# A change to a kernel

A Trainium2 kernel in raw Bass. Each change is traced through the code before it is run; then its result is given, and at the end why.

## The inputs

From the reference program:

~~~python
D_MODEL = 2048
BATCH = 1
SEQ = 256
DEPTH = 2
CHUNK = 64
N_META = 16
N_MIXERS = 2
N_S5_LAYERS = (DEPTH + 1) // 2
N_ATT_LAYERS = DEPTH // 2
EPS = 1e-6
S5_WIDTH = D_MODEL // 2
S5_GROUP = 16
S5_GROUPS = S5_WIDTH // S5_GROUP
S5_STATE = 64
DT_MIN = 1e-3
DT_MAX = 1e-1
HEAD_DIM = 64
N_HEADS = D_MODEL // HEAD_DIM
N_KV = N_HEADS // 8
GQA = N_HEADS // N_KV
Q_WIDTH = N_HEADS * HEAD_DIM
KV_WIDTH = N_KV * HEAD_DIM
WINDOW = 128
WINDOW_CHUNKS = WINDOW // CHUNK
REL_BUCKETS = 32
REL_MAX_DIST = 128
D_FF = 4 * D_MODEL
kernel_name = "hybrid_s5_swa_sink_streaming_trunk"
~~~

The reference program's inputs, by name, type and shape:

~~~text
x: float32 [1, 256, 2048]
meta_tokens: float32 [16, 2048]
norm_mix_gain: float32 [2, 2048]
norm_mlp_gain: float32 [2, 2048]
s5_w_in: float32 [1, 2048, 1024]
s5_log_dt: float32 [1, 64]
s5_a_re: float32 [1, 64, 64]
s5_a_im: float32 [1, 64, 64]
s5_b_re: float32 [1, 64, 64, 16]
s5_b_im: float32 [1, 64, 64, 16]
s5_c_re: float32 [1, 64, 16, 64]
s5_c_im: float32 [1, 64, 16, 64]
s5_d: float32 [1, 1024]
s5_w_glu: float32 [1, 1024, 1024]
s5_b_glu: float32 [1, 1024]
s5_w_out: float32 [1, 1024, 2048]
attn_w_qkv: float32 [1, 2048, 2560]
attn_q_gain: float32 [1, 64]
attn_k_gain: float32 [1, 64]
attn_sinks: float32 [1, 32]
attn_w_o: float32 [1, 2048, 2048]
rel_bias_table: float32 [32, 32]
mlp_w1: float32 [2, 2048, 8192]
mlp_w2: float32 [2, 8192, 2048]
~~~

## The kernel

This version passes the check below. Parts that the changes do not touch are left out, as marked.

~~~python
import math
from contextlib import ExitStack
import numpy as np
import concourse.bass as bass
from concourse import mybir
F32, F32R, I32 = mybir.dt.float32, mybir.dt.float32r, mybir.dt.int32
ACT, ALU, AX = mybir.ActivationFunctionType, mybir.AluOpType, mybir.AxisListType
D, NMETA, SEQ = 2048, 16, 256
L = NMETA + SEQ
KT = D // 128
EPS = 1e-6
WIDTH, GROUPS, GCH, STATE = D // 2, 64, 16, 64
CT = WIDTH // 128
PAIRS = GROUPS // 2
CHUNKS = L // 2
# ... lines 16 to 18 left out
KEYS = 2 * CHUNK + NMETA
MH = NMETA // 2
WIN = slice(MH, MH + 2 * CHUNK)
BLOCK = CHUNK + NMETA
# ... lines 23 to 44 left out
V_GAIN, V_D, V_BGLU, V_QG, V_KG, NVEC = 0, 64, 72, 80, 81, 82
REL0 = L - 1
# ... lines 47 to 67 left out
def trunk(nc, x, meta, g_mix, g_mlp, w_in, log_dt, a_re, a_im, b_re, b_im, c_re, c_im, d_skip,
          w_glu, b_glu, w_out, w_qkv, q_gain, k_gain, sinks, w_o, rel_table, w1, w2,
          consts, onehot, out):
    ctx = ExitStack()
    sems = {}
    def sem(name):
        if name not in sems:
            sems[name] = ctx.enter_context(nc.semaphore(name))
        return sems[name]
    def sb(name, shape, dt=F32):
        return ctx.enter_context(nc.sbuf_tensor(name, shape, dt))
    def at(offset, name, shape, dt=F32):
        with ExitStack() as st:
            if offset:
                st.enter_context(nc.sbuf_tensor(f"below_{name}", [128, offset // 4], F32))
            return st.enter_context(nc.sbuf_tensor(name, shape, dt))
# ... lines 84 to 86 left out
    def twice(table, i):
        return view(table[:, 4 * i:4 * i + 4, :], BOTH)
    def by_pair(t):
        if not isinstance(t, bass.AP):
            t = t[:, :, :]
        return t.rearrange("p k (a c) -> p k a c", a=4)
    def view(ap, dims):
        return bass.AP(ap.tensor, ap.offset, [list(ap.ap[0])] + [list(d) for d in dims])
    with ctx:
        h = sb("h", [128, KT, L])
        raw = sb("raw", [128, RING, 2, 512])
        cst = sb("cst", [128, 6, 128])
        vecs = sb("vecs", [128, NVEC])
        hbglu = sb("hbglu", [128, 8])
        sinkb = sb("sinkb", [128, NH])
        var = sb("var", [128, L])
        rs0 = sb("rs0", [128, L])
        rstd = sb("rstd", [128, L])
# ... lines 105 to 107 left out
        acc = ctx.enter_context(nc.psum_tensor("acc", [128, 8, 512], F32))
        ident, ones, block64 = cst[:, 0, :], cst[:, 1, :], cst[:, 2, :]
        mask2, mask32 = cst[:, 3, :], cst[:, 4, :]
        steps, mask8, mask16 = cst[:, 5, 0:25], cst[:, 5, 32:40], cst[:, 5, 40:56]
        HG, A0, AR, WS = 0, 34816, 52224, 139264
        whi = at(WS, "whi", [128, RING, 2, 512], F32R)
        wlo = at(WS + 16384, "wlo", [128, RING, 2, 512], F32R)
        hg_hi = at(HG, "hg_hi", [128, KT, L], F32R)
        hg_lo = at(HG + 17408, "hg_lo", [128, KT, L], F32R)
        a_hi = at(A0, "a_hi", [128, CT, L], F32R)
        a_lo = at(A0 + 8704, "a_lo", [128, CT, L], F32R)
        rbuf = at(AR, "rbuf", [128, 4, L])
        asq = at(AR + 4352, "asq", [128, 4, L])
        sqb = at(AR + 8704, "sqb", [128, 4, L])
        ssq = at(AR + 13056, "ssq", [128, 4, L])
        hg = at(HG, "hg", [128, KT, L])
        wb = at(HG + 17408, "wb", [128, CT, 2, 2, 128])
        gt = at(HG + 17408, "gt", [128, CT, 2, L], F32R)
        g_hi, g_lo = gt[:, :, 0, :], gt[:, :, 1, :]
        u = at(A0, "u", [128, CT, L])
        rot = at(A0 + 8704, "rot", [128, 2, 4 * CHUNKS])
        angs = at(AR + 69760, "angs", [128, PAIRS, 25])
        ms2 = at(A0 + 11904, "ms2", [128, D // 8])
        angr = at(AR + 61568, "angr", [128, PAIRS, 25])
        ca = at(AR, "ca", [128, 2, 2, CT, 128])
        craw = at(AR, "craw", [128, 2, 4, 128])
        braw = at(AR + 16384, "braw", [PAIRS, 2, 2 * STATE * GCH])
        bp = at(AR + 16384, "bp", [128, 2, 2, PAIRS * 32])
        zc = [at(AR + 16384 + 4352 * k, f"zc{k}", [128, 2, 4 * CHUNKS]) for k in range(2)]
        zs = [at(AR + 25088, "zs0", [128, 2, 4 * CHUNKS]), at(AR + 32768, "zs1", [128, 2, 4 * CHUNKS])]
        tb = at(AR + 29440, "tb", [128, 2, CHUNKS])
        thb = at(AR + 30528, "thb", [128, 2, CHUNKS])
        ghb = at(AR + 31616, "ghb", [128, 2, CHUNKS])
        btmp = at(AR + 32768, "btmp", [128, 2, PAIRS, GCH])
        z = [at(A0 + 13056, "z0", [128, 2, 4 * CHUNKS]), at(AR + 37120, "z1", [128, 2, 4 * CHUNKS])]
        dssq = at(AR + 37120, "dssq", [128, 3, 128])
        biast = at(AR + 38656, "biast", [NH, NREL])
        oh = at(AR + 40000, "oh", [32, NREL])
        tbl = at(AR + 41344, "tbl", [32, NH])
        decay = [at(AR + 41472 + 2176 * k, f"decay{k}", [128, 4 * CHUNKS]) for k in range(2)]
        prow = at(AR + 41472, "prow", [PAIRS, 3, 128])
        dtrow = at(AR + 43008, "dtrow", [PAIRS, 2])
        kd = at(AR + 45824, "kd", [128, 2, CT, 128])
        warm = at(AR + 45824, "warm", [128, 128])
        prm = at(AR + 54016, "prm", [128, 27, PAIRS])
        cc = at(AR + 57472, "cc", [128, 2, PAIRS, GCH])
        cw = [at(AR + 61568 + 4096 * k, f"cw{k}", [128, 2, PAIRS, GCH]) for k in range(2)]
        bc = [at(AR + 73856 + 4096 * k, f"bc{k}", [128, 2, PAIRS, GCH]) for k in range(2)]
        vrow = at(AR + 84368, "vrow", [NVEC, 128])
# ... lines 157 to 163 stand in the diff
        bias_m = at(AR + 34816, "bias_m", [128, 2, NH, NMETA])
        qn = at(AR + 38912, "qn", [128, 4, SEQ])
        kk = at(AR + 43008, "kk", [128, NKV, (NC + 1) * BLOCK + NMETA])
        qmean = at(AR + 49664, "qmean", [128, SEQ])
        nsink = at(AR + 51200, "nsink", [128, NH])
        pnw = at(AR + 53760, "pnw", [128, HEADS, 128])
        pnm = at(AR + 57856, "pnm", [128, HEADS, NMETA])
        ptw = at(AR + 58368, "ptw", [128, HEADS, 128])
        ptm = at(AR + 62464, "ptm", [128, 128])
        small = at(AR + 62976, "small", [128, 18, HEADS])
        qsq = at(AR + 63552, "qsq", [128, 4, SEQ])
        o_sb = at(AR + 67648, "o_sb", [128, KT, SEQ])
        vpad = at(AR + 67648, "vpad", [128, 2, NMETA + CHUNK + SEQ])
        vmd = at(AR + 70336, "vmd", [128, 2, HEADS, NMETA])
        ksq = at(AR, "ksq", [128, 2, L])
        kv_ = at(AR + 2176, "kv_", [128, 2, L])
        ky = at(AR + 4352, "ky", [128, 2, L])
        vw = at(A0, "vw", [128, NC, NKV, HD])
        vm = at(A0 + 4096, "vm", [128, NKV, HEADS, HD])
        kvb = at(A0 + 12288, "kvb", [128, 4, L])
        o_hi = at(HG, "o_hi", [128, KT, SEQ], F32R)
        o_lo = at(HG + 17408, "o_lo", [128, KT, SEQ], F32R)
        hg3 = at(AR + 17408, "hg3", [128, 2, KT, L], F32R)
        hg3_hi, hg3_lo = hg3[:, 0, :, :], hg3[:, 1, :, :]
        gained = [(hg_hi, hg_lo)] * 3 + [(hg3_hi, hg3_lo)]
        def y_of(i):
            return acc[:, 6 + i % 2, 0:L].rearrange("p (r c) -> p r c", r=2)
        out_rows = at(HG, "out_rows", [128, 2, D])
# ... lines 192 to 196 left out
        def load_half(sp, h0, i, src):
            if h0 >= RING:
                sp.wait_ge(sem("lo_split"), half(h0 - RING + 1, i))
            else:
                sp.wait_ge(sem("in_used"), N_IN - RING + h0 + 1)
            sp.dma_start(raw[:, h0 % RING, :, :], src).then_inc(s_raw[h0 % RING], 16)
        def split_hi(act, h0, i=None):
# ... lines 204 to 208 left out
            nc.scalar.activation(whi[:, k, :, :], raw[:, k, :, :], ACT.Copy).then_inc(sem("hi_split"), 1)
# ... lines 210 to 228 left out
        ALLT, REAL = slice(0, L), slice(NMETA, L)
# ... lines 230 to 236 left out
        def norm_act(act, k, g, cols, written):
            act.wait_ge(*written)
            for t in range(4 * g, 4 * g + 4):
                last = nc.scalar.activation(gained[k][0][:, t, cols], h[:, t, cols], ACT.Copy,
                                            scale=vecs[:, V_GAIN + 16 * k + t:V_GAIN + 16 * k + t + 1])
# ... lines 242 to 246 left out
        def norm_dve(dve, k, g, cols):
            dve.wait_ge(sem("hg_hi_ready"), 4 * (k - 1) + g + 1)
            for t in range(4 * g, 4 * g + 4):
                last = nc.vector.scalar_tensor_tensor(
                    out=gained[k][1][:, t, cols], in0=h[:, t, cols],
                    scalar=vecs[:, V_GAIN + 16 * k + t:V_GAIN + 16 * k + t + 1],
# ... lines 253 to 257 left out
        def norm_pe(pe, k, bank, cols):
            n = cols.stop - cols.start
            for g in range(4):
                pe.wait_ge(sem("ssq_ready"), 4 * (k - 1) + g + 1)
                m = nc.tensor.matmul(acc[:, bank, 0:n], ones, ssq[:, g, cols], start=g == 0, stop=g == 3)
# ... lines 263 to 272 left out
        def norm_var_dve(dve, k, cols):
            n = cols.stop - cols.start
            dve.wait_ge(sem("stat_ready"), k + 1)
            nc.vector.tensor_scalar(var[:, cols], acc[:, STAT_BANK[k], 0:n], 1.0 / D, EPS, ALU.mult,
# ... lines 277 to 309 left out
        def mm_wide(pe, h0, bset, kt, first, last):
            pe.wait_ge(sem("lo_split"), h0 + 1)
            k = h0 % RING
            for n in range(4):
                for t in range(2):
                    cols = slice(128 * n, 128 * n + 128)
                    nc.tensor.matmul(acc[:, 4 * bset + n, :], whi[:, k, t, cols], hg3[:, :, kt + t, REAL],
                                     start=first and t == 0, stop=False, skip_group_check=True)
                    m = nc.tensor.matmul(acc[:, 4 * bset + n, 0:SEQ], wlo[:, k, t, cols], hg3_hi[:, kt + t, REAL],
                                         start=False, stop=last and t == 1, skip_group_check=True)
            m.then_inc(sem("half_used"), 1)
        def mlp1_pe(pe, c):
            h0, g0 = H_MLP1 + 32 * c, G_MLP1 + 6 * c
            for g in range(2):
                def ready(j):
                    if c == 0 and g == 0 and j % 2 == 0:
                        pe.wait_ge(sem("hg_ready"), 8 + j // 2 + 1)
                    if c == 0 and g == 0 and j == 6:
                        pe.wait_ge(sem("group_out"), g0)
                        norm_pe(pe, 3, STAT_BANK[3], REAL)
# ... lines 330 to 335 left out
            for kk_, (g, j) in enumerate(W2_ORDER):
                bank = W2_BANK[g]
                if j == 0:
                    pe.wait_ge(sem("group_out"), g0 + 1 + g // 2)
                if j == 0 and c == 0:
                    for tb in range(2):
                        for t in range(4):
                            nc.tensor.matmul(acc[:, bank + tb, 128 * t:128 * t + 128],
                                             h[:, 4 * g + t, NMETA + 128 * tb:NMETA + 128 * tb + 128], ident,
# ... lines 345 to 349 left out
                for t in range(2):
                    for tb in range(2):
                        rows = slice(128 * tb, 128 * tb + 128)
                        for n, (xx, w) in enumerate(((a_hi, whi), (a_lo, whi), (a_hi, wlo))):
                            m = nc.tensor.matmul(acc[:, bank + tb, :], xx[:, 2 * j + t, rows], w[:, k, t, :],
# ... lines 355 to 357 left out
        def mlp_dve(dve, H, G, layer, c, i, cols, last_chunk):
# ... lines 359 to 367 left out
            for j in range(32):
                ends = ENDS[layer].get(j)
                if ends is not None:
# ... lines 371 to 374 left out
                    if ends < 2:
# ... lines 376 to 383 left out
                        nc.vector.scalar_tensor_tensor(
                            out=rbuf[:, :, 0:n], in0=src, scalar=0.0,
                            in1=view(rstd[:, cols], [[0, 4], [1, n]]),
# ... lines 387 to 405 left out
        def bias_load(eng, k):
            bd = bias_dram
            if k < 2:
                eng.dma_start(bias_w[64 * k:64 * k + 64, :, :],
                              bass.AP(bd.tensor, REL0 - 2 * CHUNK + 1,
                                      [[1, 64], [NREL, NH], [1, 128]])).then_inc(sem("bias_landed"), 16)
            else:
                pr, par = (k - 2) // 2, k % 2
                first = REL0 - NMETA - CHUNK * (2 * pr + par + 1) + 1
                eng.dma_start(bias_m[64 * par:64 * par + 64, pr, :, :],
                              bass.AP(bd.tensor, first, [[1, 64], [NREL, NH], [1, NMETA]])).then_inc(sem("bias_landed"), 16)
        def mlp_act(act, H, G, layer, c, i, cols, last_chunk):
            h0, g0 = (H + 32 * c, G + 6 * c) if i is None else (H, G)
            n = cols.stop - cols.start
            for j in range(32):
# ... lines 421 to 430 left out
                if ends in (0, 1):
                    cnt = 16 * layer + ends + (2 * c if i is None else 2 * i)
                    if layer:
# ... lines 434 to 436 left out
                        nc.scalar.activation(rbuf[:, :, 0:n], acc[:, low:low + 4, n:2 * n],
                                             ACT.Copy).then_inc(sem("low_part"), 1)
# ... lines 439 to 443 left out
                    nc.scalar.activation(a_hi[:, 4 * ends:4 * ends + 4, 0:n], asq[:, :, 0:n],
                                         ACT.Copy).then_inc(sem("a_hi_ready"), 1)
# ... lines 446 to 448 left out
        (ARE, AIM, LDT, DT, LRE, LIM, MAG, F1, SH, SN, BRE, NBIM, BIM, FRE, NFIM, FIM, AR2, NAI2, AI2, MAGT, FH, FL,
         T0, T1, T2, T3, T4) = range(27)
        ANGLE_PART = [slice(0, 8), slice(8, PAIRS)]
        def P(k):
            return prm[:, k, :]
        def raw_in(k, cols=256):
            return raw[:, k, :, :].rearrange("p t (a n) -> p (t a) n", n=cols)
        IN_BANK = [0, 1, 6, 7, 0, 1, 0, 1]
        def u_count(i):
            return max(i, 1)
        @block.sync
        def _(sp):
            sp.dma_start(prow[:, 0, :], a_re[0].rearrange("(q g) p -> q (g p)", g=2)).then_inc(sem("par_landed"), 16)
            sp.dma_start(prow[:, 1, :], a_im[0].rearrange("(q g) p -> q (g p)", g=2)).then_inc(sem("par_landed"), 16)
            sp.dma_start(dtrow[:, :], log_dt[0].rearrange("(q g) -> q g", g=2)).then_inc(sem("par_landed"), 16)
            def x_block(b):
                for tb in range(2):
                    sp.dma_start(xs[:, tb, 512 * b:512 * b + 512],
                                 x[0, 128 * tb:128 * tb + 128, 512 * b:512 * b + 512]).then_inc(sem(f"x_landed{b}"), 16)
            def in_weights(k):
                if k < RING:
                    src, dst = w_in[0][512 * k:512 * k + 512, 0:256], raw_in(k)
                else:
                    sp.wait_ge(sem("in_used"), k - RING + 1)
# ... lines 473 to 487 stand in the diff
            for k in range(3, N_IN):
                in_weights(k)
            def stream(h0, w, n_groups, halves, col0=0):
                for g in range(n_groups):
                    for j in range(halves):
                        src = w[256 * j:256 * j + 256, col0 + 512 * g:col0 + 512 * g + 512]
                        load_half(sp, h0 + halves * g + j, None, src.rearrange("(t p) n -> p t n", p=128))
            def stream_mlp(H, layer):
                with sp.Fori(0, 8) as c:
                    for g in range(2):
                        for j in range(8):
                            src = w1[layer, 256 * j:256 * j + 256, bass.ds(c * 1024 + 512 * g, 512)]
                            load_half(sp, H + 8 * g + j, c, src.rearrange("(t p) n -> p t n", p=128))
                    for k, (g, j) in enumerate(W2_ORDER if layer else [(g, j) for g in range(4) for j in range(4)]):
                        src = w2[layer, bass.ds(c * 1024 + 256 * j, 256), 512 * g:512 * g + 512]
                        load_half(sp, H + 16 + k, c, src.rearrange("(t p) n -> p t n", p=128))
            stream(H_GLU, w_glu[0], 2, 4)
            stream(H_OUT, w_out[0], 4, 4)
            stream_mlp(H_MLP0, 0)
            stream(H_QKV, w_qkv[0], 1, 8, D)
            stream(H_QKV + 8, w_qkv[0], 4, 8)
            for k, (g, j) in enumerate(WO_ORDER):
                src = w_o[0, 256 * j:256 * j + 256, 512 * g:512 * g + 512]
                load_half(sp, H_WO + k, None, src.rearrange("(t p) n -> p t n", p=128))
            stream_mlp(H_MLP1, 1)
            for g in range(4):
                sp.wait_ge(sem("group_out"), G_MLP1 + 44 + g + 1)
                sp.dma_start(out[0].rearrange("(b p) n -> p b n", p=128)[:, :, 512 * g:512 * g + 512],
                             out_rows[:, :, 512 * g:512 * g + 512]).then_inc(sem("out_landed"), 16)
            sp.wait_ge(sem("out_landed"), 4 * 16)
        @block.tensor
        def _(pe):
            tr = nc.tensor.transpose
            def warm_up(n):
                for _ in range(n):
                    nc.tensor.matmul(acc[:, 0, 0:128], warm[:, :], warm[:, :], start=True, stop=True)
            pe.wait_ge(sem("warm_ready"), 1)
            warm_up(4)
            pe.wait_ge(sem("ident_landed"), 16)
            pe.wait_ge(sem("dt_spread"), 1)
            for k in range(3):
                m = tr(acc[:, 6, PAIRS * k:PAIRS * (k + 1)], prow[:, k, :], ident[0:PAIRS, 0:PAIRS])
            m.then_inc(sem("par_tr"), 1)
# ... lines 531 to 549 stand in the diff
                for c in range(GCH):
                    m = tr(acc[:, 6 + part, PAIRS * c:PAIRS * (c + 1)], braw[:, part, c::GCH],
                           ident[0:PAIRS, 0:PAIRS])
                m.then_inc(sem("b_tr"), 1)
            def c_turn(part):
                pe.wait_ge(sem(f"c_landed{part}"), 16 * 8)
                pe.wait_ge(sem("x_out"), 8)
                for t in range(4):
# ... lines 558 to 563 stand in the diff
                    m = nc.tensor.matmul(acc[:, IN_BANK[n], 0:L], raw_in(k)[:, t, 128 * n:128 * n + 128],
                                         hg[:, 4 * k + t, :], start=k == 0 and t == 0, stop=k == 3 and t == 3)
                if n:
                    m.then_inc(sem("in_used"), 1)
            def in_half(k):
                i = k // 2
                if k == 4:
                    pe.wait_ge(sem("bc_ready"), 1)
                if k == 8:
                    pe.wait_ge(sem("kd_ready"), 1)
                if k in (12, 14):
                    pe.wait_ge(sem("u_out"), u_count(i - 2))
                pe.wait_ge(s_raw[k % RING], 16 * (k // RING + 1))
                for t in range(8):
                    m = nc.tensor.matmul(acc[:, IN_BANK[i], 0:L], raw_in(k % RING, 128)[:, t, :],
# ... lines 579 to 608 stand in the diff
            pe.wait_ge(sem("ssqc_ready"), 1)
            pe.wait_ge(sem("steps_landed"), 16)
            nc.tensor.matmul(acc[0:NMETA, 2, 0:2], mask16, ssqc[:, 4:6], start=True,
                             stop=True).then_inc(sem("meta_ssq"), 1)
            in_first(3, 1)
            in_half(4)
            def wb_turn(k):
                if k == 0:
                    pe.wait_ge(sem("sums_made"), 1)
                if k == 1:
                    pe.wait_ge(sem("rstd_out"), 1)
                    pe.wait_ge(sem("cc_out"), 2)
                if k >= 2:
                    pe.wait_ge(sem("wb_ready"), k - 1)
                pe.wait_ge(sem("bp_ready"), k // 2 + 1)
                for i in range(CT):
                    m = tr(acc[:, 2 + 2 * (k % 2) + i // 4, 128 * (i % 4):128 * (i % 4) + 128],
                           bp[:, k // 2, k % 2, 128 * i:128 * i + 128], ident)
                m.then_inc(sem("wb_tr"), 1)
            wb_turn(0)
            pe.wait_ge(sem("ones_made"), 1)
            pe.wait_ge(sem("dssq_ready"), 1)
            pe.wait_ge(sem("cc_out"), 1)
            for tb in range(2):
                nc.tensor.matmul(acc[:, 4, NMETA + 128 * tb:NMETA + 128 * tb + 128], ones, dssq[:, tb, :],
                                 start=True, stop=True, skip_group_check=True)
            nc.tensor.matmul(acc[:, 4, 0:NMETA], ones[0:NMETA, :], dssq[0:NMETA, 2, 0:NMETA], start=True, stop=True,
# ... lines 636 to 670 left out
            def s5_out(i):
                bank = 6 + i % 2
# ... lines 673 to 678 left out
                for r, power, s in ((0, 0, 0), (1, 1, 0), (1, 0, 1)):
                    nc.tensor.matmul(acc[:, bank, CHUNKS * r:CHUNKS * (r + 1)], kd[:, power, i, :],
# ... lines 681 to 685 left out
                for r in range(2):
                    for part, zz, k in ((0, zc, 0), (1, zc, 1), (1, zs, 0), (0, zs, 1)):
                        for a in range(4):
                            m = nc.tensor.matmul(
                                acc[32 * a:32 * a + 32, bank, CHUNKS * r + 1:CHUNKS * (r + 1)],
# ... lines 691 to 693 left out
            def glu_part(j, n0):
# ... lines 695 to 699 left out
                for n in range(n0, n0 + 2):
                    for t in range(2):
                        for p, (w, xx) in enumerate(((whi, g_hi), (whi, g_lo), (wlo, g_hi))):
                            m = nc.tensor.matmul(acc[:, n, 0:L], w[:, k, t, 128 * n:128 * n + 128], xx[:, 2 * j + t, :],
# ... lines 704 to 738 left out
            def kv_stats():
# ... lines 740 to 742 left out
                pe.wait_ge(sem("cst_landed"), 16)
                for t in range(2):
                    nc.tensor.matmul(acc[:, t, 0:L], block64, ksq[:, t, :], start=True, stop=True)
                    for c in range(NC):
                        tr(acc[:, 2 + t, 128 * c:128 * c + 128],
                           vpad[:, t, NMETA + CHUNK * c:NMETA + CHUNK * c + 128], ident)
                    m = tr(acc[:, t, 384:512], vmd[:, t, :, :].rearrange("p a b -> p (a b)"), ident)
# ... lines 750 to 758 left out
            def q_turn(n):
                pe.wait_ge(sem("q_mean"), n + 1)
                for pr in range(2):
                    m = tr(acc[:, 2, SEQ + 128 * pr:SEQ + 128 * pr + 128], qmean[:, 128 * pr:128 * pr + 128], ident)
                m.then_inc(sem("q_turned"), 1)
            def scores(s):
# ... lines 765 to 771 left out
                for t in range(4):
                    for par in range(2):
                        rows = slice(64 * par, 64 * par + 64)
                        bank, col = (4 + par, KEYS * t) if t < 3 else (6 + par, 2 * KEYS)
                        for cp in range(2):
                            c = 2 * pr + cp
                            keys = kk[rows, n, BLOCK * c:BLOCK * c + 2 * (BLOCK + MH)]
                            m = nc.tensor.matmul(
                                acc[64 * cp:64 * cp + 64, bank, col:col + KEYS].rearrange("p (b k) -> p b k", b=2),
# ... lines 781 to 784 left out
            def turn_probs(s):
# ... lines 786 to 791 left out
                for hh in range(HEADS):
                    tr(acc[:, 2 + hh // 4, 128 * (hh % 4):128 * (hh % 4) + 128], pnw[:, hh, :], ident)
                tr(acc[:, 6, 0:128], pnm[:, :, :].rearrange("p a b -> p (a b)"),
                   ident).then_inc(sem("t_ready"), 1)
# ... lines 796 to 826 left out
            for g in range(5):
# ... lines 828 to 848 left out
                for j in range(8):
# ... lines 850 to 855 left out
                    mm_half(pe, H_QKV + 8 * g + j, None, 4 if g == 1 else 0, hg_hi, hg_lo, 2 * j, REAL, j == 0, j == 7, True,
# ... lines 857 to 864 left out
                    if g == 0:
                        pe.wait_ge(sem("group_out"), G_WO)
                    if g == 1:
                        pe.wait_ge(sem("s_read"), 8)
                    if g == 2:
                        pe.wait_ge(sem("group_out"), G_WO + 1)
                if k == 0:
                    pe.wait_ge(sem("o_first"), 1)
                elif g == 0 and (j == 1 or j % 2 == 0):
                    pe.wait_ge(sem("o_ready"), j // 2 + 1)
                mm_half(pe, H_WO + k, None, WO_BANK[g], o_hi, o_lo, 2 * j, slice(0, SEQ), j == 0, j == 7, True,
                        (lambda: q_stat(3)) if k == 0 else None)
                if k < 8:
                    attend(3, k)
            for c in range(8):
                mlp1_pe(pe, c)
        @block.scalar
        def _(act):
            act.dma_start(cst[:, 0, :], consts[:, 0:128]).then_inc(sem("ident_landed"), 16)
            act.dma_start(vrow[0:KT, :], g_mix[0].rearrange("(a b) -> a b", b=128)).then_inc(sem("gain_landed"), 16)
            act.dma_start(cst[:, 5, 0:56], consts[:, 640:696]).then_inc(sem("steps_landed"), 16)
            act.wait_ge(sem("gain_tr"), 1)
            nc.scalar.activation(vecs[:, 0:KT], acc[:, 7, 0:KT], ACT.Copy).then_inc(sem("gain_out"), 1)
            act.wait_ge(sem("gain_out"), 1)
            def x_unit(n):
# ... lines 890 to 899 stand in the diff
                nc.scalar.activation(dst_half, src, ACT.Sin, scale=SIN_FULL / 2).then_inc(sem(done), 1)
            def spread(dst, src, ready, n, done):
                act.wait_ge(sem(ready), n)
                for g in range(2):
                    ps = slice(64 * g, 64 * g + 64)
                    op = nc.scalar.activation(dst[ps, :, :].rearrange("p k (q g c) -> p k q g c", g=2, c=GCH)[:, :, :, g, :],
                                              src[ps, :, :, :], ACT.Copy)
                op.then_inc(sem(done), 1)
            x_unit(0)
            x_unit(1)
            turns(P(F1), P(SH), P(SN), "turn_ready", "turn_sines")
            def squares(part):
                act.wait_ge(sem("sums_zero"), 1)
                for b in range(2):
                    cols = slice(1024 * part, 1024 * part + 1024)
                    op = nc.scalar.activation(xs[:, b, cols], xs[:, b, cols], ACT.Square,
# ... lines 916 to 929 stand in the diff
            squares(1).then_inc(sem("ssqc_ready"), 1)
            for part in range(2):
                act.wait_ge(sem("c_tr"), part + 1)
                nc.scalar.activation(cc[:, part, :, :], acc[:, 4 + part, :].rearrange("p (q c) -> p q c", c=GCH),
                                     ACT.Copy, scale=(1.0, -1.0)[part]).then_inc(sem("cc_out"), 1)
            act.wait_ge(sem("bp_zero"), 1)
            spread(bp[:, 0, :, :], bc[0], "bc_ready", 1, "bp_ready")
            act.wait_ge(sem("bp_zero"), 2)
            spread(bp[:, 1, :, :], bc[1], "bc_ready", 2, "bp_ready")
            act.wait_ge(sem("roots_ready"), 1)
            for b in range(2):
                nc.scalar.activation(dssq[:, b, :], ident, ACT.Copy, scale=roots[:, 1, b:b + 1])
            nc.scalar.activation(dssq[0:NMETA, 2, 0:NMETA], ident[0:NMETA, 0:NMETA], ACT.Copy,
                                 scale=roots[0:NMETA, 1, 2:3]).then_inc(sem("dssq_ready"), 1)
            def decays(i):
                if i == 0:
                    act.wait_ge(sem("ones_made"), 1)
                    act.wait_ge(sem("decay_zero"), 1)
                    act.wait_ge(sem("square_ready"), 1)
                if i >= 2:
                    act.wait_ge(sem("scan_ready"), i - 1)
                for a in range(4):
                    op = nc.scalar.activation(decay[i % 2][:, CHUNKS * a + 1:CHUNKS * (a + 1)], view(ones[:, 0:1], [[0, CHUNKS - 1]]), ACT.Copy,
                                              scale=prm[:, MAGT, 4 * i + a:4 * i + a + 1])
# ... lines 954 to 963 left out
            def wb_out(k):
                act.wait_ge(sem("wb_tr"), k + 1)
                b = 2 + 2 * (k % 2)
                nc.scalar.activation(wb[:, :, k // 2, k % 2, :],
                                     acc[:, b:b + 2, :].rearrange("p b (t n) -> p (b t) n", t=4),
                                     ACT.Copy).then_inc(sem("wb_ready"), 1)
            def responses_out():
                act.wait_ge(sem("kd_tr"), 1)
                act.wait_ge(sem("steps_landed"), 16)
                for g in range(2):
                    for q in range(4):
                        op = nc.scalar.activation(kd[:, :, :, 32 * q + 16 * g:32 * q + 16 * g + 16],
                                                  acc[:, 0:2, :].rearrange("p k (i q c) -> p k i q c", i=CT, c=GCH)[:, :, :, q, :],
                                                  ACT.Copy, scale=mask8[:, 2 * q + g:2 * q + g + 1])
# ... lines 978 to 992 left out
            for i in range(CT):
# ... lines 994 to 1007 left out
                nc.scalar.activation(view(g_hi[:, i, :], BY_CHUNK), ghb[:, :, :], ACT.Copy, scale=0.5).then_inc(sem("g_hi_ready"), 1)
# ... lines 1009 to 1011 left out
            for j in range(8):
                if j % 4 == 3:
# ... lines 1014 to 1017 left out
                    for n in range(4):
                        op = nc.scalar.activation(rbuf[:, n, :], acc[:, 4 * ((G_GLU + g) % 2) + n, 0:L], ACT.Tanh,
# ... lines 1020 to 1022 left out
                    for q in range(2):
                        act.wait_ge(*((sem("group_out"), G_GLU + g + 1) if q else (sem("gate_out"), g + 1)))
                        nc.scalar.activation(a_hi[:, 4 * g + 2 * q:4 * g + 2 * q + 2, :], rbuf[:, 2 * q:2 * q + 2, :], ACT.Copy,
# ... lines 1026 to 1056 left out
            def turned(s):
                act.wait_ge(sem("t_ready"), s + 1)
                nc.scalar.activation(ptw[:, :, :].rearrange("p h (c q) -> p (h c) q", q=CHUNK)[:, :, ::-1],
                                     acc[:, 2:4, :].rearrange("p b (t q) -> p (b t) q", q=CHUNK), ACT.Copy)
                nc.scalar.activation(ptm[:, :].rearrange("p (c q) -> p c q", q=CHUNK)[:, :, ::-1],
                                     acc[:, 6, 0:128].rearrange("p (c q) -> p c q", q=CHUNK),
                                     ACT.Copy).then_inc(sem("pt_ready"), 1)
            def out_rows(s):
                n, pr = s // 2, s % 2
                act.wait_ge(sem("o_made"), s + 1)
                nc.scalar.activation(o_sb[:, 4 * n:4 * n + 4, 128 * pr:128 * pr + 128],
                                     acc[:, 7, :].rearrange("p (t q) -> p t q", t=4), ACT.Copy).then_inc(sem("o_out"), 1)
            def out_hi(n):
                act.wait_ge(sem("o_out"), 2 * n + 2)
                if n == 0:
                    act.wait_ge(sem("half_used"), H_WO)
                    nc.scalar.activation(o_hi[:, 0:2, :], o_sb[:, 0:2, :], ACT.Copy).then_inc(sem("o_hi_first"), 1)
                rows = (slice(None), slice(4 * n if n else 2, 4 * n + 4))
                nc.scalar.activation(o_hi[rows], o_sb[rows], ACT.Copy).then_inc(sem("o_hi_ready"), 1)
            def attend(n, j):
                if j == 1:
                    exps(2 * n)
                if j == 4:
                    turned(2 * n)
                    exps(2 * n + 1)
                if j == 6:
                    out_rows(2 * n)
                    turned(2 * n + 1)
# ... lines 1085 to 1107 left out
            for j in range(32):
# ... lines 1109 to 1114 left out
                if j in WO_ENDS:
                    norm_act(act, 3, WO_ENDS[j], REAL, (sem("group_out"), G_WO + WO_ENDS[j] + 1))
            mlp_act(act, H_MLP1, G_MLP1, 1, 0, None, REAL, False)
            with act.Fori(1, 7) as c:
                mlp_act(act, H_MLP1, G_MLP1, 1, None, c, REAL, False)
            mlp_act(act, H_MLP1, G_MLP1, 1, 7, None, REAL, True)
        @block.gpsimd
        def _(pool):
# ... lines 1123 to 1139 left out
            pool.dma_start(sinkb[:, :], bass.AP(sinks.tensor, sinks.offset, [[0, 128], [1, NH]])).then_inc(sem("sink_landed"), 16)
# ... lines 1141 to 1165 left out
            for s in range(8):
# ... lines 1167 to 1171 left out
                tt(pnw[:, 0:4, :], e[:, :, WIN], view(rd, [[1, 4], [0, 128]]), ALU.mult)
                tt(pnm[:, 0:4, :].rearrange("p h (b k) -> p h b k", b=2), view(e, META_ENDS), view(rd, [[1, 4], [0, 2], [0, MH]]),
                   ALU.mult).then_inc(sem("p_ready"), 1)
        @block.vector
        def _(dve):
# ... lines 1177 to 1186 left out
            v.tensor_copy(prow[:, 2, :].rearrange("q (g p) -> q g p", g=2),
                          view(dtrow[:, :], [[1, 2], [0, STATE]])).then_inc(sem("dt_spread"), 1)
# ... lines 1189 to 1221 left out
            def params_2():
# ... lines 1223 to 1225 left out
                n_ = view(steps, [[0, PAIRS], [1, 25]])
# ... lines 1227 to 1246 left out
                a = step(tt(angs[:, :, :], view(P(FH), wide), n_, ALU.mult))
# ... lines 1248 to 1258 left out
                a = step(tt(angr[:, :, :], view(P(FL), wide), n_, ALU.mult))
# ... lines 1260 to 1305 left out
            def scale(dst, src, swapped, re, im, sign, done):
                f_re = view(P(re), [[0, 2], [1, PAIRS], [0, GCH]])
                f_im = view(P(im - 1), [[PAIRS, 2], [1, PAIRS], [0, GCH]]) if sign < 0 \
                    else view(P(im), [[-PAIRS, 2], [1, PAIRS], [0, GCH]])
# ... lines 1310 to 1312 left out
            def angle_sums(k):
                q = ANGLE_PART[k]
                n = q.stop - q.start
                tt(cosb[:, q, :].rearrange("p q (a b) -> p q a b", b=8),
                   view(angs[:, q, :], [[25, n], [1, 17], [0, 8]]),
                   view(angs[:, q, 17:18], [[25, n], [0, 17], [1, 8]]), ALU.add).then_inc(sem("angle_sum"), 1)
# ... lines 1319 to 1321 left out
                stt(out=flat, in0=flat, scalar=1.0, in1=flat, op0=ALU.is_ge, op1=ALU.subtract).then_inc(sem("angle_ready"), 1)
            def u_out(i):
                n = 1 if i else 2
                dve.wait_ge(sem("in_used"), 4 + 2 * (u_count(i) - 1))
                b = IN_BANK[i]
                tt(u[:, i:i + n, :], acc[:, b:b + n, 0:L], view(rstd[:, :], [[0, n], [1, L]]),
                   ALU.mult).then_inc(sem("u_out"), 1)
            def add_skip():
                dve.wait_ge(sem("kd_ready"), 1)
                for i in range(CT):
                    op = stt(out=kd[:, 0, i, :], in0=ident, scalar=vecs[:, V_D + i:V_D + i + 1], in1=kd[:, 0, i, :],
                             op0=ALU.mult, op1=ALU.add)
                op.then_inc(sem("kd_sum"), 1)
            def token_roots():
                y, vr, t = roots[:, 1, :], roots[:, 2, :], roots[:, 3, :]
                dve.wait_ge(sem("ssqc_ready"), 1)
                tt(roots[:, 0, 0:2], ssqc[:, 0:2], ssqc[:, 2:4], ALU.add)
                dve.wait_ge(sem("meta_ssq"), 1)
                v.tensor_copy(roots[0:NMETA, 0, 2:3], acc[0:NMETA, 2, 0:1]).then_inc(sem("sums_made"), 1)
                dve.wait_ge(sem("sums_made"), 1)
                link(ts(vr, roots[:, 0, :], 1.0 / D, EPS, ALU.mult, ALU.add))
                link(ts(t.bitcast(I32), vr.bitcast(I32), 1, None, ALU.logical_shift_right))
                link(ts(y.bitcast(I32), t.bitcast(I32), -1.0, float(0x5F3759DF), ALU.mult, ALU.add))
                for _ in range(3):
                    newton(y, vr, t)
# ... lines 1347 to 1353 stand in the diff
                  view(acc[:, 7, :], [[-512, 2], [1, PAIRS], [PAIRS, GCH]]), FRE, FIM, -1, "bc_ready")
            dve.wait_ge(sem("bc_ready"), 1)
            scale(bc[1], *both(bc[0]), BRE, BIM, -1, "bc_ready")
            params_3()
            angle_sums(0)
            angle_wrap(0)
            angle_sums(1)
            token_roots()
            dve.wait_ge(sem("cc_out"), 2)
            scale(cw[0], *both(cc), BRE, BIM, 1, "cw_ready")
            dve.wait_ge(sem("stat_ready"), 1)
            v.tensor_copy(rstd[:, :], acc[:, 4, 0:L]).then_inc(sem("rstd_out"), 1)
            dve.wait_ge(sem("rstd_out"), 1)
            u_out(0)
            angle_wrap(1)
            dve.wait_ge(sem("cw_ready"), 1)
            scale(cw[1], *both(cc), AR2, AI2, 1, "cw_ready")
            dve.wait_ge(sem("start_out"), 2)
            ts(hbglu[:, :], vecs[:, V_BGLU:V_BGLU + 8], 0.5, None, ALU.mult)
            link(stt(out=vecs[:, V_KG:V_KG + 1], in0=vecs[:, V_QG:V_QG + 1], scalar=HD ** -0.5,
                     in1=vecs[:, V_KG:V_KG + 1], op0=ALU.mult, op1=ALU.mult))
            dve.wait_ge(sem("cos_ready"), 1)
            def rotate_in(i):
                zz = z[i % 2]
                vin = view(acc[:, 2:6, 0:2 * CHUNKS], [[CHUNKS, 2], [512, 4], [1, CHUNKS]])
# ... lines 1379 to 1423 left out
            def s5_low(i):
                dve.wait_ge(sem("g_hi_ready"), i + 1)
                stt(out=view(g_lo[:, i, :], BY_CHUNK), in0=ghb[:, :, :], scalar=0.5, in1=view(g_hi[:, i, :], BY_CHUNK),
# ... lines 1427 to 1500 left out
            def read_scores(s, half_):
                p, root = s_sb[s % 2], small[:, 12 + s % 2, :]
                if half_ == 0:
# ... lines 1504 to 1506 left out
                    link(tt(p[:, 0:4, :].rearrange("p (t b) k -> p b t k", b=2),
                            acc[:, 4:6, 0:2 * KEYS].rearrange("p b (t k) -> p b t k", k=KEYS),
                            view(root, [[1, 2], [2, 2], [0, KEYS]]), ALU.mult))
                else:
                    tt(p[:, 4:8, :], acc[:, 4:8, 2 * KEYS:3 * KEYS],
                       view(root[:, 4:8], [[1, 4], [0, KEYS]]), ALU.mult).then_inc(sem("s_read"), 1)
            def softmax_max(s, half_):
# ... lines 1514 to 1520 left out
                ends = view(p, META_ENDS)
# ... lines 1522 to 1529 left out
            def softmax_den(s, half_):
# ... lines 1531 to 1535 left out
                if half_:
# ... lines 1537 to 1540 left out
                    tt(pnw[:, hs, :], e[:, :, WIN], view(rd, [[1, 4], [0, 128]]), ALU.mult)
                    tt(pnm[:, hs, :].rearrange("p h (b k) -> p h b k", b=2), view(e, META_ENDS),
                       view(rd, [[1, 4], [0, 2], [0, MH]]), ALU.mult).then_inc(sem("p_high_ready"), 1)
# ... lines 1544 to 1572 left out
            for j in range(40):
# ... lines 1574 to 1576 left out
                if j % 8 == 7:
                    dve.wait_ge(sem("half_used"), H_QKV + j + 1)
                    b = 4 * ((G_QKV + g) % 2)
                    if g == 0:
                        tt(kvb[:, :, :], acc[:, b:b + 4, 0:L], view(rstd[:, :], [[0, 4], [1, L]]),
# ... lines 1582 to 1584 left out
                        v.tensor_copy(vpad[:, :, 0:NMETA], kvb[:, 2:4, 0:NMETA])
                        v.tensor_copy(vpad[:, :, NMETA + CHUNK:], kvb[:, 2:4, NMETA:])
                        v.tensor_copy(vmd[:, :, :, :], view(kvb[:, 2:4, 0:NMETA], [[L, 2], [0, HEADS], [1, NMETA]])
                                      ).then_inc(sem("v_spread"), 1)
                    else:
# ... lines 1590 to 1592 left out
                        tt(qn[:, :, :].rearrange("p t (c q) -> p (t c) q", q=CHUNK)[:, :, ::-1],
                           acc[:, FIRST_Q:FIRST_Q + 2, :].rearrange("p b (c q) -> p (b c) q", q=CHUNK),
                           view(rstd[:, REAL], [[0, 4], [1, SEQ]]), ALU.mult).then_inc(sem("group_out"), 1)
# ... lines 1596 to 1606 left out
                if j == 9:
                    dve.wait_ge(sem("kv_stat"), 1)
                    ts(kv_[:, :, :], acc[:, 0:2, 0:L], EPS, None, ALU.add).then_inc(sem("kv_mean"), 1)
                    v.tensor_copy(vw[:, :, :, :].rearrange("p c (t n) d -> p t c (n d)", t=2),
                                  acc[:, 2:4, :].rearrange("p t (c e) -> p t c e", c=NC))
                    for t in range(2):
                        op = tt(vm[:, 2 * t:2 * t + 2, :, :], view(acc[:, t, 384:512], [[HD, 2], [0, HEADS], [1, HD]]),
                                view(mask8, [[0, 2], [1, HEADS], [0, HD]]), ALU.mult)
                    op.then_inc(sem("kv_read"), 1)
                if j == 10:
                    dve.wait_ge(sem("k_root"), 1)
                    newton(ky[:, :, :], kv_[:, :, :], ksq[:, :, :])
                    for n in range(NKV):
                        ps = slice(64 * (n % 2), 64 * (n % 2) + 64)
                        gain = vecs[ps, V_KG:V_KG + 1]
                        blocks = kk[ps, n, 0:(NC + 1) * BLOCK].rearrange("p (c k) -> p c k", k=BLOCK)
                        stt(out=blocks[:, 1:, MH:MH + CHUNK],
                            in0=kvb[ps, n // 2, NMETA:].rearrange("p (c k) -> p c k", k=CHUNK), scalar=gain,
                            in1=ky[ps, n // 2, NMETA:].rearrange("p (c k) -> p c k", k=CHUNK), op0=ALU.mult, op1=ALU.mult)
                        for end, m0 in ((0, 0), (MH + CHUNK, MH)):
                            op = stt(out=blocks[:, :, end:end + MH],
                                     in0=view(kvb[ps, n // 2, m0:m0 + MH], [[0, NC + 1], [1, MH]]), scalar=gain,
                                     in1=view(ky[ps, n // 2, m0:m0 + MH], [[0, NC + 1], [1, MH]]),
# ... lines 1630 to 1634 left out
            for j in range(32):
                if j in WO_ENDS:
                    g = WO_ENDS[j]
                    dve.wait_ge(sem("half_used"), H_WO + j + 1)
                    dst = h[:, 4 * g:4 * g + 4, REAL]
# ... lines 1640 to 1652 left out
                if j in WO_ENDS:
                    norm_dve(dve, 3, WO_ENDS[j], REAL)
            mlp_dve(dve, H_MLP1, G_MLP1, 1, 0, None, REAL, False)
            with dve.Fori(1, 7) as c:
                mlp_dve(dve, H_MLP1, G_MLP1, 1, None, c, REAL, False)
            mlp_dve(dve, H_MLP1, G_MLP1, 1, 7, None, REAL, True)
# ... lines 1659 to 1661 left out
def kernel(**inputs):
# ... lines 1663 to 1665 left out
    consts, onehot = shape_constants()
    arrays, args = {}, []
    for name, a in [(n, inputs[n]) for n in _INS] + [("consts", consts), ("onehot", onehot)]:
# ... lines 1669 to 1671 left out
    args.append(nc.dram_tensor("out", (1, SEQ, D), F32, kind="ExternalOutput").ap())
# ... lines 1673 to 1675 left out
~~~

## The check

Each version is built for the chip and then run in the instruction-level simulator with its race detector on. The run must end, and the outputs must be finite and agree with the reference within bounds. A version can fail by a data race, a semaphore race, a deadlock, NaN or inf, wrong values, a read of memory that it has not written, or a refusal by the build. The simulator fills memory that was never written with NaN and refuses most reads of bytes that still belong to an earlier tile.

## Change 1, to the kernel above

~~~diff
--- before.py
+++ after.py
@@ -157,7 +157,6 @@
         cosb = at(WS - 2048, "cosb", [128, PAIRS, CHUNKS])
         sinb = at(WS - 2048 + 17408, "sinb", [128, PAIRS, CHUNKS])
         xs = at(HG + 17408, "xs", [128, 2, D])
-        ms = at(A0, "ms", [NMETA, D])
         s_sb = [at(AR + 4608 * k, f"s_sb{k}", [128, HEADS, KEYS]) for k in range(2)]
         e_sb = [at(AR + 9216 + 4608 * k, f"e_sb{k}", [128, HEADS, KEYS]) for k in range(2)]
         bias_w = at(AR + 18432, "bias_w", [128, NH, 128])
@@ -473,15 +472,14 @@
                     src = w_in[0][1024 * (k % 2):1024 * (k % 2) + 1024, 64 * (k - k % 2):64 * (k - k % 2) + 128]
                     dst = raw_in(k % RING, 128)
                 sp.dma_start(dst, src.rearrange("(t p) n -> p t n", p=128)).then_inc(s_raw[k % RING], 16)
-            sp.dma_start(ms[:, :], meta).then_inc(sem("ms_landed"), 16)
+            sp.dma_start(ms2[:, :], bass.AP(meta.tensor, meta.offset,
+                                            [[D // 8, 8], [D, NMETA], [1, D // 8]])).then_inc(sem("ms2_landed"), 16)
             x_block(0)
             in_weights(0)
             x_block(1)
             for part, b in enumerate((b_re, b_im)):
                 sp.dma_start(braw[:, part, :], b[0].rearrange("(q g) p c -> q (g p c)", g=2)).then_inc(sem("b_landed"), 16)
             in_weights(1)
-            sp.dma_start(ms2[:, :], bass.AP(meta.tensor, meta.offset,
-                                            [[D // 8, 8], [D, NMETA], [1, D // 8]])).then_inc(sem("ms2_landed"), 16)
             x_block(2)
             in_weights(2)
             x_block(3)
@@ -531,19 +529,22 @@
             pe.wait_ge(sem("gain_landed"), 16)
             tr(acc[:, 7, 0:KT], vrow[0:KT, :], ident[0:KT, 0:KT]).then_inc(sem("gain_tr"), 1)
             def x_unit(n):
-                if n == 0:
-                    pe.wait_ge(sem("ms_landed"), 16)
                 if n % 2 == 0:
                     pe.wait_ge(sem(f"x_landed{n // 2}"), 32)
                 if n >= 2:
                     pe.wait_ge(sem("x_out"), n - 1)
                 for t in range(2):
                     k, bank = 2 * n + t, 2 + 2 * (n % 2) + t
-                    tr(acc[:, bank, 0:NMETA], ms[:, 128 * k:128 * k + 128], ident[0:NMETA, 0:NMETA])
                     for tb in range(2):
                         m = tr(acc[:, bank, NMETA + 128 * tb:NMETA + 128 * tb + 128],
                                xs[:, tb, 128 * k:128 * k + 128], ident)
                 m.then_inc(sem("x_tr"), 1)
+            def meta_turn():
+                pe.wait_ge(sem("ms2_landed"), 16)
+                pe.wait_ge(sem("gain_out"), 1)
+                for t in range(2):
+                    m = tr(acc[:, 7, 128 + 128 * t:256 + 128 * t], ms2[:, 128 * t:128 * t + 128], ident)
+                m.then_inc(sem("meta_tr"), 1)
             def b_turn(part):
                 pe.wait_ge(sem("b_landed"), 32)
                 pe.wait_ge(sem("start_out"), part + 1)
@@ -558,6 +559,8 @@
                     m = tr(acc[:, 4 + part, 128 * t:128 * t + 128], craw[:, part, t, :], ident)
                 m.then_inc(sem("c_tr"), 1)
             def in_first(k, n):
+                if k == 0 and n == 0:
+                    pe.wait_ge(sem("meta_out"), 1)
                 pe.wait_ge(sem("hg0_ready"), 2 * k + 2)
                 pe.wait_ge(s_raw[k], 16)
                 for t in range(4):
@@ -579,30 +582,32 @@
                                          hg[:, 8 * (k % 2) + t, :], start=k % 2 == 0 and t == 0, stop=k % 2 == 1 and t == 7)
                 m.then_inc(sem("in_used"), 1)
             warm_up(6)
+            meta_turn()
             x_unit(0)
             x_unit(1)
             warm_up(6)
             in_first(0, 0)
-            in_first(0, 1)
             x_unit(2)
-            x_unit(3)
             pe.wait_ge(sem("vec_landed"), 16 * 9)
             pe.wait_ge(sem("par_out"), 1)
             tr(acc[:, 6, 0:NVEC], vrow[:, :], ident[0:NVEC, 0:NVEC]).then_inc(sem("start_tr"), 1)
             pe.wait_ge(sem("bias_in_landed"), 32)
             pe.wait_ge(sem("gain_out"), 1)
+            pe.wait_ge(sem("meta_out"), 2)
             nc.tensor.matmul(acc[0:NH, 7, 0:NREL], tbl[:, :], oh[:, :], start=True,
                              stop=True).then_inc(sem("start_tr"), 1)
+            in_first(0, 1)
+            b_turn(0)
+            x_unit(3)
             in_first(1, 0)
-            b_turn(0)
             b_turn(1)
+            in_first(1, 1)
             x_unit(4)
-            in_first(1, 1)
             x_unit(5)
+            in_first(2, 0)
             x_unit(6)
-            in_first(2, 0)
+            in_first(2, 1)
             x_unit(7)
-            in_first(2, 1)
             c_turn(0)
             c_turn(1)
             in_first(3, 0)
@@ -890,10 +895,10 @@
                 act.wait_ge(sem("x_tr"), n + 1)
                 b = 2 + 2 * (n % 2)
                 for t in range(2):
-                    op = nc.scalar.activation(hg[:, 2 * n + t, :], acc[:, b + t, 0:L], ACT.Copy,
+                    op = nc.scalar.activation(hg[:, 2 * n + t, REAL], acc[:, b + t, REAL], ACT.Copy,
                                               scale=vecs[:, 2 * n + t:2 * n + t + 1])
                 op.then_inc(sem("hg0_ready"), 1)
-                nc.scalar.activation(h[:, 2 * n:2 * n + 2, :], acc[:, b:b + 2, 0:L], ACT.Copy).then_inc(sem("x_out"), 1)
+                nc.scalar.activation(h[:, 2 * n:2 * n + 2, REAL], acc[:, b:b + 2, REAL], ACT.Copy).then_inc(sem("x_out"), 1)
             def turns(src, dst_half, dst_full, ready, done):
                 act.wait_ge(sem(ready), 1)
                 nc.scalar.activation(dst_full, src, ACT.Sin, scale=SIN_FULL)
@@ -916,14 +921,14 @@
                                               accum_out=ssqc[:, 2 * part + b:2 * part + b + 1])
                 return op
             x_unit(2)
-            x_unit(3)
             act.wait_ge(sem("start_tr"), 1)
             nc.scalar.activation(vecs[:, KT:], acc[:, 6, KT:NVEC], ACT.Copy).then_inc(sem("start_out"), 1)
             act.wait_ge(sem("start_tr"), 2)
             nc.scalar.activation(biast[:, :], acc[0:NH, 7, 0:NREL], ACT.Copy).then_inc(sem("start_out"), 1)
+            act.dma_start(cst[:, 2, :], consts[:, 256:384]).then_inc(sem("cst_landed"), 16)
+            x_unit(3)
             squares(0)
-            act.dma_start(cst[:, 2, :], consts[:, 256:384]).then_inc(sem("cst_landed"), 16)
-            act.wait_ge(sem("ms2_landed"), 16)
+            act.wait_ge(sem("meta_tr"), 1)
             nc.scalar.activation(ms2[:, :], ms2[:, :], ACT.Square, accum_out=ssqc[:, 4:5])
             for n in range(4, 8):
                 x_unit(n)
@@ -1347,7 +1352,16 @@
                 ts(y, y, 1.0, None, ALU.mult).then_inc(sem("roots_ready"), 1)
             def both(t):
                 return t[:, :, :, :], t[:, ::-1, :, :]
+            def meta_columns():
+                turned = acc[:, 7, 128:384].rearrange("p (t b n) -> p b t n", t=2, b=8)
+                dve.wait_ge(sem("gain_out"), 1)
+                dve.wait_ge(sem("meta_tr"), 1)
+                tt(hg[:, :, 0:NMETA].rearrange("p (b t) n -> p b t n", t=2), turned,
+                   view(vecs[:, 0:KT], [[2, 8], [1, 2], [0, NMETA]]), ALU.mult).then_inc(sem("meta_out"), 1)
+                v.tensor_copy(h[:, :, 0:NMETA].rearrange("p (b t) n -> p b t n", t=2),
+                              turned).then_inc(sem("meta_out"), 1)
             params_1()
+            meta_columns()
             params_2()
             dve.wait_ge(sem("b_tr"), 2)
             scale(bc[0], acc[:, 6:8, :].rearrange("p k (c q) -> p k q c", c=GCH),
~~~

### Trace

1. The hunks, in order.
- Hunk 1 drops the buffer `ms` (at `A0`).
- Hunk 2 drops the `ms` load and `ms_landed`, and moves the `ms2` load (`ms2_landed`) to the front of the SP queue.
- Hunk 3 removes the meta transpose from PE `x_unit`; it adds `meta_turn`: reads `ms2`, writes `acc[:, 7, 128:384]`, waits `ms2_landed`, `gain_out`, increments `meta_tr`.
- Hunk 4 adds a wait `meta_out >= 1` to `in_first(0, 0)`.
- Hunk 5 reorders PE: `meta_turn`, the vrow transpose (bank 6), the bias matmul (bank 7, new wait `meta_out >= 2`), `b_turn`, `in_first`, `x_unit`.
- Hunk 6 narrows ACT `x_unit` to the columns `REAL` of `hg`, `h` and banks 2 to 5.
- Hunk 7 moves ACT `x_unit(3)` and the `cst[:, 2, :]` load; the square of `ms2` waits on `meta_tr` instead of `ms2_landed`.
- Hunk 8 adds DVE `meta_columns`: reads bank 7 and `vecs[:, 0:KT]`, writes `hg[:, :, 0:NMETA]` and `h[:, :, 0:NMETA]`, increments `meta_out` twice.

2. Does an earlier `ms2` load land on live bytes? `ms2` spans 46720 to 47744. Its neighbours: `angs` sits at `AR + 69760`, `rot` spans 43520 to 47872 and belongs to the S5 rotation, `z0` starts at 47872. No printed access to `rot` precedes the load. The removed wait on `ms_landed` goes with the only reader of `ms`.

3. Layout. The source pattern `[[256, 8], [2048, 16], [1, 256]]` puts `meta[n, 256b + j]` on partition 16b + n, column j. Transpose t gives `acc[p, 7, 128 + 128t + 16b + n] = meta[n, 256b + 128t + p]`, which is feature tile 2b + t. `turned` reads `(t b n)` as `p b t n`; `hg` is split `(b t)` with t=2, so index 2b + t. The gain view `[[2, 8], [1, 2], [0, 16]]` yields `vecs[:, 2b + t]`. For b=0, t=1 all three name tile 1; for b=7, t=1 tile 15, column 128 + 128 + 112 + n = 368 to 383. The values agree.

4. Legality. The `tt` has one PSUM input and one SBUF input, three free dims each, fp32 out to SBUF. The transposes are 128×128 fp32 inside one bank. Nothing here is refused by a printed rule.

5. Bank 7, first users. PE writes `acc[:, 7, 0:KT]`, ACT copies it and increments `gain_out`; `meta_turn` waits `gain_out >= 1` before writing the bank again. DVE reads after `meta_tr >= 1` and `gain_out >= 1`, which also covers `vecs`. The bias matmul `acc[0:NH, 7, 0:NREL]` overlaps those columns, and waits `meta_out >= 2`; the second increment rides on the `tensor_copy`, the last DVE reader. ACT copies the bank into `biast` after `start_tr >= 2`. Closed. DVE reads bank 6 while PE writes bank 7: different banks.

6. `b_turn`. Part 0 writes bank 6 after `start_out >= 1` (ACT's copy of `acc[:, 6, KT:NVEC]`), part 1 writes bank 7 after `start_out >= 2` (`biast` copy). Both increments come from ACT in order. `par_out` was waited earlier on PE. The move of `b_turn(0)` keeps its waits.

7. `hg` meta columns. Readers are `in_first` and `in_half` on PE, all behind the wait `meta_out >= 1` in `in_first(0, 0)`. ACT writes `hg[:, k, 16:272]`, DVE `hg[:, k, 0:16]`: disjoint bytes. ACT no longer reads columns 0:16 of banks 2 to 5, which nobody now writes.

8. `h` meta columns. The writer is now DVE, marked by `meta_out = 2`. PE waits for that value, so ACT inherits it at `start_tr >= 2`. The printed readers `norm_act` and `norm_dve` come long after; DVE itself has waited on `b_tr`, which PE issues after its `meta_out >= 2` wait. Ordered.

9. Neighbours on DVE. The `tt` and the `tensor_copy` both only read `turned` and write different tensors (`hg` at offset 0 of the overlay region, `h` its own allocation). No read-after-write lies between them. Value 1 of `meta_out` comes from the `tt`, value 2 from the copy, one in-order engine.

10. The in-place square of `ms2`. ACT overwrites `ms2` after `meta_tr >= 1`, attached to the last transpose; the Trainium skill, "PSUM — Partial Sum Buffer", states that matmuls start and complete in program order. `meta_tr` also implies `ms2_landed`. `sums_zero` was waited in `squares(0)` just before.

11. `squares(0)` overwrites `xs[:, b, 0:1024]`, read by PE `x_unit(0..3)` (k = 0 to 7). ACT runs `x_unit(3)` with `x_tr >= 4` immediately before it. `squares(1)` follows `x_unit(7)` with `x_tr >= 8`. Both are guarded.

12. Deadlock? PE order against ACT and DVE:
- `meta_turn` needs `gain_out`, from the gain transpose issued earlier.
- `in_first(0, 0)` needs `meta_out >= 1`: DVE must finish `params_1`. Its lines are left out. It needs `par_tr` (early) and may need `turn_sines`, which ACT issues after `x_unit(0)`, `x_unit(1)`; PE issues those two before the wait, so no cycle arises there.
- `hg0_ready >= 2` comes from ACT `x_unit(1)`.
- PE `x_unit(2)` needs `x_out >= 1`. ACT `x_unit(2)` follows `turns`, which needs `turn_ready` from DVE; PE `x_unit(2)` and ACT `x_unit(2)` keep the positions relative to `turns` that they had.
- The vrow transpose and bias matmul give `start_tr` 1 and 2; ACT then gives `start_out` 1 and 2, after its `x_unit(2)`, which has `x_tr = 3`.
- `b_turn(0)` needs `start_out >= 1`, met. PE `x_unit(3)` needs `x_out >= 2`, met; ACT `x_unit(3)` then gives `hg0_ready = 4` for `in_first(1, 0)`.
- `b_landed` is issued after `in_weights(0)` with no wait ahead. `in_first(2, 0)` needs `hg0_ready >= 6` after PE `x_unit(5)`; `x_unit(6)` needs 5, `x_unit(7)` needs 6, `c_turn` needs 8. All reachable.
The bodies that increment `vec_landed` and `bias_in_landed` are on the left-out GpSimd lines.

13. Accumulation in banks 0 and 1. The second `warm_up(6)` stands before `in_first(0, 0)`, whose first matmul has `start`. `in_first(0, 1)` starts bank 1 later; no other write enters banks 0 or 1 between. `in_used` still counts once per k, from n=1 in order 0, 1, 2, 3, and n=1 still follows n=0 for each k, so the `raw` slot is released after both readers.

14. Banks 2 to 5 rotation: PE `x_unit(n)` reuses the banks of n − 2 after `x_out >= n − 1`, unchanged by the reorder. The `cst[:, 2, :]` load moved earlier on ACT, ahead of `x_unit(3)` and `squares(0)`; its reader waits `cst_landed >= 16`.

15. Forecast. No race, cycle or wrong index follows from the printed lines. The riskiest new access is DVE's read of `acc[:, 7, 128:384]` between two PE writes of bank 7; it is closed before by `meta_tr` and after by `pe.wait_ge(sem("meta_out"), 2)`. A residual risk lies in the unseen `params_1`. The version should pass.

Verdict before the run: it passes the check (chance of passing: 84 in 100).

### Result

The version passed the check. It also gave the right result on a Trainium2 chip.

## Why change 1 passed

A near version failed with a data race:

~~~text
PsumBankConflict: PSUM bank conflict (core 0): PE WRITE(acc) and the earlier Activation READ(acc) both use PSUM bank 7, partitions 0-31, and nothing orders them: the earlier instruction is Activation instruction #4 and engine PE is only synchronized with Activation instructions through #0.
Prior Instruction I-14952 : ACT Activation wait:S[gain_tr]>=1 out=[dt.float32@vecs_set:[[82, 128], [1, 16]]] in=[dt.float32@acc_set+3584:[[4096, 128], [1, 16]], 0, 1, 0] func=ActivationFunctionType.Copy  update:S[gain_out]++1
[cut]
~~~

From that version to this one:

~~~diff
--- before.py
+++ after.py
@@ -542,4 +542,5 @@
             def meta_turn():
                 pe.wait_ge(sem("ms2_landed"), 16)
+                pe.wait_ge(sem("gain_out"), 1)
                 for t in range(2):
                     m = tr(acc[:, 7, 128 + 128 * t:256 + 128 * t], ms2[:, 128 * t:128 * t + 128], ident)
~~~

The new `meta_turn` writes PSUM bank 7 (`acc[:, 7, 128:384]`) between two other uses of that bank. Before it, ACT copies the gains out of `acc[:, 7, 0:KT]`, columns 0 to 15. The columns are disjoint, but the Trainium skill, "PSUM — Partial Sum Buffer", states that two engines on one bank × 32-partition quadrant collide even at different addresses, so the guard goes by bank.

The near version's `meta_turn` waited only on `ms2_landed`, a DMA that says nothing about ACT. Its message names that pair: a PE write to bank 7 against I-14952, the ACT copy that waits `gain_tr>=1`, reads `acc_set+3584` (7 × 512) and increments `gain_out`. The PE instruction is not printed; the one-line diff ties it to the `meta_turn` transposes. `pe.wait_ge(sem("gain_out"), 1)` orders them. In the kernel before the change the next PE write to bank 7 was the bias matmul, which already had that wait.

The rest of the chain in bank 7 holds too: DVE reads after `meta_tr` and `gain_out`; the bias matmul waits `meta_out >= 2`, raised by DVE's last read. `in_first(0, 0)` waits `meta_out >= 1` for the meta columns of `hg`, and ACT squares `ms2` in place only after `meta_tr`. The near version on a chip: not run.

The trace in hindsight. These two statements were false, and neither touched the verdict. Step 1 put the `ms2` load at the front of the SP queue; it takes the place of the `ms` load, behind the two `prow` loads and the `dtrow` load. Step 7's remark that nobody now writes columns 0:16 of banks 2 to 5 holds for `x_unit` only: `c_turn` writes them in banks 4 and 5, where ACT reads them into `cc`, and the `meta_ssq` matmul writes `acc[0:NMETA, 2, 0:2]`. Step 5 decided it by quoting the `gain_out` wait in `meta_turn`, though it did not state the bank rule that makes the wait necessary for disjoint columns. Step 15 named DVE's read of bank 7 as the riskiest access; the near version broke one link earlier, at PE's write against ACT's gain copy. Steps 5 and 12 rested on left-out lines: DVE's read of bank 6, the waits of `params_1`, and the place where `vec_landed` and `bias_in_landed` are raised. Step 5's overlap of the bias matmul rests on the unprinted `NREL`; the shared bank makes the wait needed regardless. The pass settles the doubt about a cycle through `params_1`.

To carry over. When a change adds a PE write to a PSUM bank × 32-partition quadrant that another engine has just read, check that something PE waits on proves that read complete, even if the columns are disjoint; then check the same for the new data's readers against the bank's next writer.
